# A change to a kernel

A Trainium2 kernel in Tile. Each change is traced through the code before it is run; then its result is given, and at the end why.

## The inputs

From the reference program:

~~~python
D_MODEL = 1024
BATCH = 1
SEQ = 512
DEPTH = 2
CHUNK = 64
HGRN_BLOCK = 16
SB_BLOCK = 128
N_EVEN = (DEPTH + 1) // 2
N_ODD = DEPTH // 2
A_HEADS = 4
A_DK = 128
A_DV = 128
A_QK = A_HEADS * A_DK
A_V = A_HEADS * A_DV
B_HEADS = 4
B_HD = 128
B_WIDTH = B_HEADS * B_HD
P_EVEN = 2 * A_QK + 2 * A_V + 3 * B_WIDTH
MIX_EVEN = A_V + B_WIDTH
C_HEADS = 8
C_DQK = 64
C_DV = 128
C_QK = C_HEADS * C_DQK
C_V = C_HEADS * C_DV
C_CONV = 4
P_ODD = 2 * C_QK + 2 * C_V + 2 * C_HEADS
FFN_DIM = 2816
FFN_CONV = 3
EPS = 1e-6
kernel_name = 'hybrid_hgrn2_stickbreak_mlstm_convglu'
_drawn_inputs = setup_inputs
def setup_inputs(seed: int = 0) -> dict:
    key = jax.random.key(seed)
    ks = jax.random.split(key, 24)
    def nrm(k, shape, scale):
        return jax.random.normal(k, shape, jnp.float32) * scale
    d = D_MODEL
    gate_b = jnp.concatenate([
        nrm(ks[13], (N_ODD, C_HEADS), 0.1),
        jnp.linspace(3.0, 6.0, C_HEADS, dtype=jnp.float32)[None, :] + nrm(ks[14], (N_ODD, C_HEADS), 0.1)], axis=-1)
    return {
        'x': nrm(ks[0], (BATCH, SEQ, d), 1.0),
        'c': nrm(ks[1], (BATCH, d), 1.0),
        'ada_w': nrm(ks[2], (DEPTH, d, 6 * d), 0.5 * d ** -0.5),
        'ada_b': nrm(ks[3], (DEPTH, 6 * d), 0.02),
        'norm_mix_g': 1.0 + nrm(ks[4], (DEPTH, d), 0.02),
        'norm_ffn_g': 1.0 + nrm(ks[5], (DEPTH, d), 0.02),
        'even_w_in': nrm(ks[6], (N_EVEN, d, P_EVEN), d ** -0.5),
        'even_w_out': nrm(ks[7], (N_EVEN, MIX_EVEN, d), MIX_EVEN ** -0.5),
        'hgrn_lb': nrm(ks[8], (N_EVEN, A_QK), 0.5),
        'hgrn_norm_g': 1.0 + nrm(ks[9], (N_EVEN, A_V), 0.02),
        'odd_w_in': nrm(ks[10], (N_ODD, d, P_ODD), d ** -0.5),
        'odd_conv_w': nrm(ks[11], (N_ODD, C_CONV, 2 * C_QK), C_CONV ** -0.5),
        'odd_conv_b': nrm(ks[12], (N_ODD, 2 * C_QK), 0.02),
        'odd_gate_b': gate_b,
        'odd_norm_g': 1.0 + nrm(ks[15], (N_ODD, C_V), 0.02),
        'odd_w_out': nrm(ks[16], (N_ODD, C_V, d), C_V ** -0.5),
        'ffn_w_in': nrm(ks[17], (DEPTH, d, 2 * FFN_DIM), d ** -0.5),
        'ffn_conv_w': nrm(ks[18], (DEPTH, FFN_CONV, FFN_DIM), FFN_CONV ** -0.5),
        'ffn_conv_b': nrm(ks[19], (DEPTH, FFN_DIM), 0.02),
        'ffn_w_out': nrm(ks[20], (DEPTH, FFN_DIM, d), FFN_DIM ** -0.5),
        'final_g': 1.0 + nrm(ks[21], (d,), 0.02),
    }
def setup_inputs(seed=0):
    import zlib
    import numpy as np
    out = dict(_drawn_inputs(seed))
    spreads = {}
    factors = {'norm_mix_g': 6.407,
     'norm_ffn_g': 6.259,
     'hgrn_norm_g': 8.0,
     'odd_conv_b': 64.0,
     'odd_norm_g': 200.0,
     'ffn_conv_b': 8.0,
     'final_g': 20.989}
    for name, (base, spread) in spreads.items():
        noise = np.random.default_rng([zlib.crc32(name.encode()), seed]).standard_normal(out[name].shape)
        drawn = base * np.exp(spread * noise) if base else spread * noise
        out[name] = jnp.asarray(drawn.astype(out[name].dtype))
    for name, factor in factors.items():
        out[name] = (out[name] * factor).astype(out[name].dtype)
    return out
~~~

## The kernel

This version passes the check below. Parts that the changes do not touch are left out, as marked.

~~~python
from contextlib import ExitStack, nullcontext
import concourse.bass as bass
import concourse.tile as tile
from concourse import mybir
from concourse.masks import make_identity
from concourse._compat import with_exitstack
F32 = mybir.dt.float32
F32R = mybir.dt.float32r
U8 = mybir.dt.uint8
AF = mybir.ActivationFunctionType
ALU = mybir.AluOpType
P = 128
D = 1024
T = 512
KD = D // P
NCH = T // P
F = 2816
NF = F // P
EPS = 1e-6
NHA = 4
NHB = 4
NHC = 8
LEVELS = 7
PAR = {}
# ... lines 25 to 30 left out
NPAR = _n
WEIGHTS = ("even_w_in", "even_w_out", "odd_w_in", "odd_w_out", "ffn_w_in", "ffn_w_out")
class Weight:
    def __init__(self, name, index):
        self.name, self.index = name, index
    def __getitem__(self, key):
        rows, cols = key
        return self.name, self.index, rows.start or 0, rows.stop or D, cols.start, cols.stop
class Packer:
    def __init__(self):
        self.sets, self.size = {}, 0
    def place(self, srcs):
        key = tuple(srcs)
        if key not in self.sets:
            n = sum((r1 - r0) // P * (c1 - c0) for _, _, r0, r1, c0, c1 in key)
            self.sets[key] = (self.size, n)
            self.size += P * n
        return self.sets[key]
    def fill(self, flat, arrays):
        for key, (o, n) in self.sets.items():
            to = flat[o:o + P * n].reshape(P, -1, sum(c1 - c0 for *_, c0, c1 in key))
            at = 0
            for name, i, r0, r1, c0, c1 in key:
                to[:, :, at:at + c1 - c0] = arrays[name][i, r0:r1, c0:c1].reshape(-1, P, c1 - c0).transpose(1, 0, 2)
                at += c1 - c0
@with_exitstack
def trunk(ctx: ExitStack, tc: tile.TileContext, packer, xT, par_d, masks_d, adaT, wflat, outT):
    nc = tc.nc
    even_w_in, even_w_out, odd_w_in, odd_w_out, ffn_w_in, ffn_w_out = (
        [Weight(name, i) for i in range(2)] for name in WEIGHTS)
    NW, NR, NS, NQ, NA = 44, 2, 10, 2, 2
    const = ctx.enter_context(tc.tile_pool(name="const", bufs=1))
    work = ctx.enter_context(tc.tile_pool(name="work", bufs=NW))
    rawp = ctx.enter_context(tc.tile_pool(name="rawp", bufs=NR))
    wsp = ctx.enter_context(tc.tile_pool(name="wsp", bufs=NS))
    small = ctx.enter_context(tc.tile_pool(name="small", bufs=4))
    acc = ctx.enter_context(tc.tile_pool(name="acc", bufs=4, space=bass.MemoryType.PSUM))
    mxp = ctx.enter_context(tc.tile_pool(name="mxp", bufs=4, space=bass.MemoryType.PSUM))
    uid = [0]
    def nm(s):
        uid[0] += 1
        return f"{s}_{uid[0]}"
    def wt(name, shape=None, dt=F32):
        t = work.tile([P, 520], dt, tag="w", name=nm(name))
        if shape is None:
            return t[:, 0:T]
        n = 1
        for d in shape[1:]:
            n *= d
        t = t[:shape[0], 0:n]
        return t if len(shape) == 2 else t.rearrange("p (a b) -> p a b", a=shape[1])
    def ps_acc():
        return acc.tile([P, T], F32, tag="acc", name=nm("acc"))
    def ps_mx():
        return mxp.tile([P, T], F32, tag="mx", name=nm("mx"))
    def drain(gen, hooks=None):
        for i, _ in enumerate(gen):
            if hooks and i in hooks:
                hooks[i]()
    pin = tc.keep_in_program_order
    def behind():
        for ins in reversed(nc.cur_bb.bb.instructions):
            if ins.engine == mybir.EngineType.PE:
                return tc.issue_after(ins)
        return nullcontext()
    par = const.tile([P, NPAR], F32, name="par")
    nc.sync.dma_start(par, par_d)
    def pc(name, i=0, n=1):
        o = PAR[name] + i
        return par[:, o:o + n]
    x = [const.tile([P, T], F32, name=f"x{j}") for j in range(KD)]
    for j in range(KD):
        nc.sync.dma_start(x[j], xT[j * P:(j + 1) * P, :])
    masks = const.tile([P, LEVELS, 256], U8, name="masks")
    ident = const.tile([P, P], F32, name="ident")
    make_identity(nc, ident)
    ones1 = const.tile([P, 1], F32, name="ones1")
    nc.vector.memset(ones1, 1.0)
    mhalf = const.tile([P, NCH], F32, name="mhalf")
    nc.gpsimd.memset(mhalf, -0.5)
    eps_t = const.tile([P, 1], F32, name="eps_t")
    nc.gpsimd.memset(eps_t, EPS)
    cs = const.tile([P, KD], F32, name="cs")
    nc.scalar.activation(cs, pc("c", 0, 8), AF.Sigmoid)
    nc.vector.tensor_mul(cs, cs, pc("c", 0, 8))
    csb = const.tile([P, D], F32, name="csb")
# ... lines 117 to 121 left out
    gains = const.tile([P, 12], F32, name="gains")
    nc.gpsimd.tensor_scalar(gains[:, 0:4], pc("hgrn_g", 0, 4), float(P) ** 0.5, None, op0=ALU.mult)
    nc.gpsimd.tensor_scalar(gains[:, 4:12], pc("onorm_g", 0, 8), float(P) ** 0.5, None, op0=ALU.mult)
    mod = const.tile([P, 96], F32, name="mod")
    affA = const.tile([P, 4, KD], F32, name="affA")
    def ada_load(layer, c, tile_):
        r0 = (layer * 48 + c) * P
        nc.sync.dma_start(tile_, adaT[r0:r0 + P, :])
    def ada_column(layer, c, tile_):
        o = layer * 48 + c
        return nc.vector.tensor_tensor_reduce(out=tile_, in0=tile_, in1=csb, scale=1.0, scalar=pc("ada_b", o),
                                       op0=ALU.mult, op1=ALU.add, accum_out=mod[:, o:o + 1])
    def ada_many(layer, chunks):
        for cb in chunks:
            for c in range(cb * 4, cb * 4 + 4):
                r = ada_tile("adaraw")
                ada_load(layer, c, r)
                pin(ada_column(layer, c, r))
                yield 0
    def spread(gen, side, first, every):
        for i, n in enumerate(gen):
            if i >= first and (i - first) % every == 0:
                next(side, None)
            yield n
    def modc(layer, part, j):
        o = layer * 48 + part * 8 + j
        return mod[:, o:o + 1]
    def make_affine(layer, which, j0=0, n=KD):
        g = pc("mix_g" if which == 0 else "ffn_g", layer * 8 + j0, n)
        o = layer * 48 + (1 if which == 0 else 4) * 8 + j0
        i = layer * 2 + which
        return nc.vector.scalar_tensor_tensor(affA[:, i, j0:j0 + n], mod[:, o:o + n], 1.0, g, op0=ALU.add, op1=ALU.mult)
    def load(raw, srcs):
        o, n = packer.place(srcs)
        nc.sync.dma_start(raw, wflat[o:o + P * n].rearrange("(p n) -> p n", p=P))
    def load_blocks(tile_, at, i0, n, add=False):
        o, m = at + i0 * P * T, n * P * T
        eng = nc.gpsimd if add else nc.sync
        eng.dma_start(tile_.rearrange("p (b c) -> p b c", b=n),
                      wflat[o:o + m].rearrange("(b p c) -> p b c", b=n, p=P),
                      **({"accum_op": ALU.add} if add else {}))
    gate = []
    homes = ("raw", "pr", "qw")
    turn = [0, 3]
    def raw_tile(name, n=D, tag=None):
        if n <= T:
            return rawp.tile([P, T], F32, tag="rawq", name=nm(name), bufs=NQ)[:, :n]
        if tag is None:
            tag = homes[turn[0] % turn[1]]
            turn[0] += 1
        return rawp.tile([P, D], F32, tag=tag, name=nm(name))[:, :n]
    def ada_tile(name):
        return rawp.tile([P, D], F32, tag="ada", name=nm(name), bufs=NA)
    def w_tiles(n, name):
        if n <= T:
            return tuple(wsp.tile([P, T], F32R, tag="wq", name=nm(name), bufs=NQ)[:, :n] for _ in range(2))
        return tuple(wsp.tile([P, D], F32R, tag="ws", name=nm(name))[:, :n] for _ in range(2))
    def split_w(src, name):
        hi, lo = w_tiles(src.shape[1], name)
        with tc.issue_after(gate[0]) if gate else nullcontext():
            nc.scalar.copy(hi, src)
        nc.vector.tensor_sub(lo, src, hi.bitcast(F32))
        return hi, lo
    class Split:
        def __init__(self, cols, ku, pieces):
            self.cols, self.ku, self.pieces = cols, ku, pieces
        def get(self, k, sl):
            o = k % self.ku * self.cols
            return tuple(t[:, o + sl.start:o + sl.stop] for t in self.pieces[k // self.ku])
    def load_split(src, kn, cols, name="w"):
        ku = D // cols
        pieces = []
        wname, i, r0, r1, c0, c1 = src
        for k0 in range(0, kn, ku):
            k1 = min(k0 + ku, kn)
            raw = raw_tile(name + "raw", (k1 - k0) * cols)
            load(raw, [(wname, i, r0 + k0 * P, r0 + k1 * P, c0, c1)])
            pieces.append(split_w(raw, name))
        return Split(cols, ku, pieces)
    def split_act(src, name):
        hi = wt(name + "h", dt=F32R)
        lo = wt(name + "l", dt=F32R)
        nc.scalar.copy(hi, src)
        nc.vector.tensor_sub(lo, src, hi.bitcast(F32))
        return hi, lo
    def mm3(out, ah, al, bh, bl, start, stop):
        nc.tensor.matmul(out, ah, bh, start=start, stop=False)
        nc.tensor.matmul(out, ah, bl, start=False, stop=False)
        nc.tensor.matmul(out, al, bh, start=False, stop=stop)
    def fm_piece(w, c0, h, sink, tiles=2, halves=False):
        ws_ = load_split(w[:, c0:c0 + tiles * P], KD, tiles * P)
        pss = [ps_acc() for _ in range(tiles)] if halves else None
        if halves:
            for hf in range(2):
                ts = slice(hf * 256, hf * 256 + 256)
                for s in range(tiles):
                    sl = slice(s * P, (s + 1) * P)
                    for k in range(KD):
                        mm3(pss[s][:, ts], *ws_.get(k, sl), h[k][0][:, ts], h[k][1][:, ts], k == 0, k == KD - 1)
                        yield 1
            for s in range(tiles):
                sink(s, pss[s])
            return
        for s in range(tiles):
            ps = ps_acc()
            sl = slice(s * P, (s + 1) * P)
            for k in range(KD):
                mm3(ps, *ws_.get(k, sl), h[k][0], h[k][1], k == 0, k == KD - 1)
                yield 1
            sink(s, ps)
    def tm_block(w, c0, h, sink):
        ws_ = load_split(w[:, c0:c0 + 512], KD, 512)
        for t in range(NCH):
            ps = ps_acc()
            ts = slice(t * P, (t + 1) * P)
            for k in range(KD):
                wh, wl = ws_.get(k, slice(0, 512))
                ah, al = h[k]
                nc.tensor.matmul(ps, ah[:, ts], wh, start=(k == 0), stop=False)
                nc.tensor.matmul(ps, ah[:, ts], wl, start=False, stop=False)
                nc.tensor.matmul(ps, al[:, ts], wh, start=False, stop=(k == KD - 1))
                yield 1
            sink(t, ps)
    class Stat:
        def __init__(self, t0, n):
            self.t0, self.n, self.count = t0, n, 0
            self.sl = slice(t0, t0 + n)
            self.sum = None
        def add(self, j):
            s = small.tile([P, 256], F32, tag="sq", name=nm("sq"), bufs=3)[:, :self.n]
            nc.scalar.activation(s, x[j][:, self.sl], AF.Square)
            self.count += 1
            if self.count == 1:
                self.sum = s
            elif self.count < KD:
                if self.count == 2:
                    first, self.sum = self.sum, small.tile([P, 256], F32, tag="sqa", name=nm("sqa"), bufs=2)[:, :self.n]
                    nc.vector.tensor_add(self.sum, first, s)
                else:
                    nc.vector.tensor_add(self.sum, self.sum, s)
            else:
                self.last = s
        def ssq(self):
            self.ps = ssq_of((self.sum, self.last), self.n // P)
        def rstd(self):
            return rstd_of(self.ps, self.n // P)
    def ssq_of(parts, nt):
        ps = ps_mx()
        for i, s in enumerate(parts):
            with behind():
                for t in range(nt):
                    nc.tensor.matmul(ps[:, t:t + 1], s[:, t * P:(t + 1) * P], ones1, start=(i == 0 and t == 0),
                                     stop=(i == len(parts) - 1), skip_group_check=True)
        return ps
    def rstd_of(ps, nt):
        v = small.tile([P, NCH], F32, tag="nv", name=nm("nv"))[:, :nt]
        nc.scalar.activation(v, ps[:, 0:nt], AF.Identity, bias=eps_t, scale=1.0 / D)
        r = small.tile([P, NCH], F32, tag="nr", name=nm("nr"))[:, :nt]
        nc.gpsimd.tensor_tensor(r, v, mhalf[:, :nt], op=ALU.pow)
        rb = ps_mx()
        with behind():
            for t in range(nt):
                nc.tensor.transpose(rb[:, t * P:(t + 1) * P], r[:, t:t + 1].to_broadcast([P, P]), ident)
        return rb[:, :nt * P]
    class Handoff:
        last = False
        def __init__(self, layer, which):
            self.layer, self.which = layer, which
            self.h = [None] * KD
            self.full = [None] * KD
            self.st = [None, None]
        def ssq(self, hf):
            if hf == 0:
                make_affine(self.layer, self.which)
            self.st[hf].ssq()
        def mod(self, hf):
            st = self.st[hf]
            modulate(self.layer, self.which, self.h, st.rstd(), st.sl, self.full if self.which else None)
        def hooks(self, hf, i0, i1):
            return {i0: lambda: self.ssq(hf), i1: lambda: self.mod(hf)}
    def modulate(layer, which, h, rb, sl, raws=None):
        i = layer * 2 + which
        n = sl.stop - sl.start
        for j in range(KD):
            if h[j] is None:
                h[j] = (wt("hh", dt=F32R), wt("hl", dt=F32R))
                if raws is not None:
                    raws[j] = wt("hraw")
            hi, lo = h[j][0][:, sl], h[j][1][:, sl]
            t1 = (small.tile([P, 256], F32, tag="t1", name=nm("t1"), bufs=2)[:, :n] if raws is None
                  else raws[j][:, sl])
            nc.vector.scalar_tensor_tensor(t1, x[j][:, sl], affA[:, i, j:j + 1], rb, op0=ALU.mult, op1=ALU.mult)
            sh = modc(layer, 0 if which == 0 else 3, j)
            nc.scalar.activation(hi, t1, AF.Identity, bias=sh)
            nc.vector.scalar_tensor_tensor(lo, t1, sh, hi.bitcast(F32), op0=ALU.add, op1=ALU.subtract)
    def x_update(ps, layer, which, j, sl=slice(0, T)):
        g = modc(layer, 2 if which == 0 else 5, j)
        nc.vector.scalar_tensor_tensor(x[j][:, sl], ps, g, x[j][:, sl], op0=ALU.mult, op1=ALU.add)
    def halves_out(w, row0, kn, acts, layer, which, hand, i0, i1, ksplit=None):
        cols = 512 if kn <= 4 else 256
        nb = cols // P
        n = D // cols
        held = {}
        hooks = hand.hooks(0, i0, i1)
        for hf in range(2):
            st = hand.st[hf] = Stat(hf * 256, 256)
            done = 0
            for cb in (range(n) if hf == 0 else reversed(range(n))):
                if hf == 0 or cb + 3 < n:
                    held[cb] = load_split(w[row0:row0 + kn * P, cb * cols:(cb + 1) * cols], kn, cols)
                pss = [None] * nb
                ranges = [range(kn)]
                if hf == 0 and cb == 0 and ksplit:
                    ranges = [range(ksplit), range(ksplit, kn)]
                for ks_ in ranges:
                    for s in range(nb):
                        if pss[s] is None:
                            pss[s] = ps_acc()[:, :256]
                        ps = pss[s]
                        cl = slice(s * P, (s + 1) * P)
                        for k in ks_:
                            mm3(ps, *held[cb].get(k, cl), acts[k][0][:, st.sl], acts[k][1][:, st.sl],
                                k == 0, k == kn - 1)
                            yield 1
                        if ks_[-1] != kn - 1:
                            continue
                        j = cb * nb + s
                        x_update(ps, layer, which, j, st.sl)
                        st.add(j)
                        if hf == 1 and done in hooks:
                            hooks[done]()
                        done += 1
    def partial_out(w, row0, kn, acts, layer, which):
        for cb in range(2):
            ws_ = load_split(w[row0:row0 + kn * P, cb * 512:(cb + 1) * 512], kn, 512)
            for s in range(4):
                ps = ps_acc()
                cl = slice(s * P, (s + 1) * P)
                for k in range(kn):
                    mm3(ps, *ws_.get(k, cl), acts[k][0], acts[k][1], k == 0, k == kn - 1)
                    yield 1
                x_update(ps, layer, which, cb * 4 + s)
    def head_rstd(ops_list, scales=None):
        ssq = small.tile([P, NCH], F32, tag="hs", name=nm("hs"))
        for t in range(NCH):
            junk = small.tile([P, P], F32, tag="junk", name=nm("junk"), bufs=2)
            if scales is None:
                nc.scalar.activation(junk, ops_list[t], AF.Square, accum_out=ssq[:, t:t + 1])
            else:
                nc.scalar.activation(junk, ops_list[t], AF.Square, scale=scales[:, t:t + 1], accum_out=ssq[:, t:t + 1])
        r = small.tile([P, NCH], F32, tag="hr", name=nm("hr"))
        nc.gpsimd.tensor_scalar(r, ssq, P * EPS, None, op0=ALU.add)
        nc.gpsimd.tensor_tensor(r, r, mhalf, op=ALU.pow)
        return r
# ... lines 376 to 395 left out
    def hgrn_head(hd, q, Q, f, k, va, sgs, out):
        ST = wt("ST", [P, NCH, P])
# ... lines 398 to 405 left out
        for l in range(LEVELS):
# ... lines 407 to 420 left out
            pn = small.tile([P, 256], F32, tag="pb", name=nm("pb"))
# ... lines 422 to 460 left out
        on = wt("on", [P, NCH, P])
# ... lines 462 to 473 left out
    def sb_head(hd, q, k, vb, out):
        sc = float(P) ** -0.5
        AT = [wt("AT") for _ in range(NCH)]
# ... lines 477 to 507 left out
        hi = wt("obh", dt=F32R)
        lo = wt("obl", dt=F32R)
# ... lines 510 to 513 left out
    def even_layer():
# ... lines 515 to 519 left out
        last_keep = [None]
        def keep(dst, i0, name):
            def sink(s, ps):
                dst[i0 + s] = wt(name)
                nc.scalar.copy(dst[i0 + s], ps)
                last_keep[0] = nc.cur_bb.bb.instructions[-1]
            return sink
        ws, aq, xs = {}, {}, {}
        def w_load(k):
            hi, lo = w_tiles(D, "w0")
            raw = ada_tile("wraw")
            rows = slice(k * P, (k + 1) * P)
            load(raw, [w[rows, 3072:3584], w[rows, 2560:3072]])
            ws[k, 0] = hi, lo, raw
        def ada_pair(k):
            aq[k] = raw_tile("adaraw"), raw_tile("adaraw")
            ada_load(0, 8 + k, aq[k][0])
            ada_load(0, k, aq[k][1])
        def scale_of(k):
            pin(ada_column(0, 8 + k, aq[k][0]))
            pin(make_affine(0, 0, k, 1))
        def shift_of(k):
            pin(ada_column(0, k, aq[k][1]))
        def w_hi(k):
            hi, lo, raw = ws[k, 0]
            pin(nc.scalar.copy(hi, raw))
        def w_lo(k):
            hi, lo, raw = ws[k, 0]
            pin(nc.vector.tensor_sub(lo, raw, hi.bitcast(F32)))
        def scaled(k, by):
            xs[k] = wt("xr")
            pin(nc.vector.tensor_mul(xs[k], x[k], by))
        def h_hi(k):
            h[k] = (wt("hh", dt=F32R), wt("hl", dt=F32R))
            a, sh = affA[:, 0, k:k + 1], modc(0, 0, k)
            pin(nc.scalar.activation(h[k][0], xs[k], AF.Identity, bias=sh, scale=a))
            gate[:] = [pin(nc.scalar.activation(xs[k], xs[k], AF.Identity, bias=sh, scale=a)).ins]
        def h_lo(k):
            pin(nc.vector.tensor_sub(h[k][1], xs[k], h[k][0].bitcast(F32)))
        def products(k):
            wh, wl, _ = ws[k, 0]
            for n, (act, wt_) in enumerate(((h[k][0], wh), (h[k][0], wl), (h[k][1], wh))):
                s0, s1 = (k == 0 and n == 0), (k == KD - 1 and n == 2)
                for i in range(NCH):
                    nc.tensor.matmul(vps[i], act[:, i * P:(i + 1) * P], wt_[:, 0:512], start=s0, stop=s1)
                for i in range(NHB):
                    nc.tensor.matmul(kps[i], wt_[:, 512 + i * P:512 + (i + 1) * P], act, start=s0, stop=s1)
# ... lines 567 to 611 left out
        for c in range(NCH):
            nc.gpsimd.tensor_copy(masks[:, :, c * 64:(c + 1) * 64], mraw)
        def f_sink(i0):
            def sink(s, ps):
                j = i0 + s
                ff[j] = f = wt("f")
                k = wt("k")
                nc.scalar.activation(f, ps, AF.Sigmoid)
                nc.scalar.activation(k, ps, AF.Sigmoid, scale=-1.0)
                nc.vector.tensor_scalar(f, f, oml[:, j:j + 1], lb[:, j:j + 1], op0=ALU.mult, op1=ALU.add)
                nc.gpsimd.tensor_scalar(k, k, oml[:, j:j + 1], 0.0, op0=ALU.mult, op1=ALU.add)
                kk[j] = k
            return sink
        def q_sink(i0):
            def sink(s, ps):
                j = i0 + s
                q = wt("q")
                nc.scalar.copy(q, ps)
                Qa[j] = wt("Q")
                nc.vector.tensor_mul(Qa[j], ps, ff[j])
                qa[j] = q
            return sink
        sgs = [None] * 4
        def g_sink(i0):
            def sink(s, ps):
                sg = wt("sg")
                nc.scalar.activation(sg, ps, AF.Sigmoid)
                nc.vector.tensor_mul(sg, sg, ps)
                sgs[i0 + s] = sg
            return sink
        lb = const.tile([P, 4], F32, name="lb")
        oml = const.tile([P, 4], F32, name="oml")
        le = small.tile([P, 4], F32, tag="le", name="le", bufs=1)
        lr = small.tile([P, 4], F32, tag="lr", name="lr", bufs=1)
# ... lines 646 to 674 left out
    def odd_gates(h):
        w = odd_w_in[0]
        graw = small.tile([P, 128], F32, tag="graw", name="graw", bufs=1).rearrange("p (k c) -> p k c", k=KD)
# ... lines 678 to 689 left out
        H = NHC
# ... lines 691 to 707 left out
        A = [wt("A", [H, T]) for _ in range(NCH)]
        base = wt("base", [H, T])
        nc.vector.tensor_sub(base, ig, b)
        M = wt("M", [H, T])
        prev = 0.0
        for ct in range(NCH):
# ... lines 714 to 716 left out
            if ct + 1 < NCH:
                mp = small.tile([H, 1], F32, tag="mp", name=nm("mp"))
# ... lines 719 to 727 left out
    def gate_cols(rows):
        base, A, M, m = rows
        H = NHC
# ... lines 731 to 733 left out
        idh = ident[0:H, 0:H]
        def colT(src):
            nonlocal ncol
            nc.tensor.transpose(cps[:, ncol:ncol + H], src, idh)
            ncol += H
            return ncol - H
# ... lines 740 to 750 left out
        cols = const.tile([P, 144], F32, name="gcols")
# ... lines 752 to 755 left out
    def mlstm_head(hd, qk, va, gates, finish, before=None, pause=0):
# ... lines 757 to 760 left out
        cols, aidx, mo, eo = gates
# ... lines 762 to 770 left out
        W = []
# ... lines 772 to 775 left out
        for kb in range(NCH):
# ... lines 777 to 783 left out
            E = ebuf[kb]
# ... lines 785 to 799 left out
        g = small.tile([P, NCH], F32, tag="g", name=nm("g"))
        nums = []
        for half in range(2):
# ... lines 803 to 814 left out
            nc.vector.reciprocal(gh, gh)
            nums.append(nv)
        yield ML_A
        r = head_rstd([nums[c // 2][:, c % 2, 0:128] for c in range(NCH)], g)
        nc.gpsimd.tensor_mul(r, r, g)
        yield ML_STEP
        for half in range(2):
# ... lines 822 to 830 left out
    def odd_layer(hand):
# ... lines 832 to 836 left out
        def v_sink(cb):
            def sink(t, ps):
                v = wt("vc", [P, 4, 130])
                nc.scalar.copy(v[:, :, 0:128], ps.rearrange("p (a e) -> p a e", a=4))
                nc.gpsimd.memset(v[:, :, 128:129], 1.0)
                va[t][cb] = v
            return sink
        def conv_sink(i0):
            def sink(s, ps):
                j = i0 + s
                cv = wt("cv")
                nc.scalar.activation(cv, ps, AF.Identity, bias=pc("oconv_b", j), scale=pc("oconv_w", 24 + j))
                for tap in range(3):
                    sh = 3 - tap
                    nc.vector.scalar_tensor_tensor(cv[:, sh:], ps[:, :T - sh], pc("oconv_w", tap * 8 + j), cv[:, sh:],
                                                   op0=ALU.mult, op1=ALU.add)
                cvs[j] = cv
            return sink
        def silu(j):
            sg = wt("sg")
            nc.scalar.activation(sg, cvs[j], AF.Sigmoid)
            nc.vector.tensor_mul(cvs[j], cvs[j], sg)
            src = cvs[j]
            parts = []
            low = wt("kl", dt=F32R) if j >= 4 else None
            for i in range(2):
                own, oth = slice(i * 64, i * 64 + 64), slice(64 - i * 64, 128 - i * 64)
                st = wt("stk", dt=F32R)
                nc.scalar.copy(st[own], src[own])
                if j < 4:
                    nc.vector.tensor_sub(st[oth], src[own], st[own].bitcast(F32))
                else:
                    nc.gpsimd.tensor_copy(st[oth], src[own])
                    nc.vector.tensor_sub(low[own], src[own], st[own].bitcast(F32))
                parts.append(st)
            qk[j] = (parts, low)
        def og_sink(i0):
            def sink(s, ps):
                t = wt("og")
                nc.scalar.copy(t, ps)
                ogs[i0 + s] = t
            return sink
        sig = [None] * 8
        def finish(j, yT):
            if sig[j] is None and ogs[j] is not None:
                open_gates(range(j - j % 2, j - j % 2 + 2))
            if sig[j] is None:
                ys[j] = wt("yT")
                nc.scalar.copy(ys[j], yT)
                return
            nc.vector.scalar_tensor_tensor(sig[j], yT, gains[:, 4 + j:5 + j], sig[j], op0=ALU.mult, op1=ALU.mult)
            o[j] = split_act(sig[j], "oc")
        def open_gates(js):
            for j in js:
                if sig[j] is not None:
                    continue
                nc.scalar.activation(ogs[j], ogs[j], AF.Sigmoid)
                sig[j] = ogs[j]
            for j in js:
                if ys[j] is not None and o[j] is None:
                    finish(j, ys[j])
        drain(tm_block(w, 1024, h, v_sink(0)), hand.hooks(1, 8, 12))
        rows = odd_gates(h)
        drain(fm_piece(w, 0, h, conv_sink(0)))
        gates = []
        drain(fm_piece(w, 512, h, conv_sink(4)), {6: lambda: gates.extend(gate_cols(rows))})
        def silus(*js):
            for j in js:
                silu(j)
        silus(0, 4)
        befores = {1: lambda: silus(1, 5), 3: lambda: silus(2, 6), 4: lambda: open_gates(range(4)),
                   5: lambda: silus(3, 7)}
        def cover():
            yield from fm_piece(w, 2048, h, og_sink(0))
            yield from tm_block(w, 1536, h, v_sink(1))
            yield from fm_piece(w, 768, h, conv_sink(6))
            yield from fm_piece(w, 256, h, conv_sink(2))
            yield from fm_piece(w, 2304, h, og_sink(2))
            yield from fm_piece(w, 2560, h, og_sink(4))
            yield from fm_piece(w, 2816, h, og_sink(6))
            yield from partial_out(odd_w_out[0], 0, 4, o[:4], 1, 0)
        cov = spread(cover(), ada_many(1, range(6, 12)), 0, 5)
        def ready(i):
            need = [cvs[i // 2], cvs[4 + i // 2], va[3][i // 4]]
            if i == 3:
                need += [cvs[2], cvs[6]]
            elif i > 3:
                need += cvs + ogs[:4] + [ys[3] if o[3] is None else o[3]]
            return all(n is not None for n in need)
        chains = [(lambda i=i: ready(i),
                   lambda i=i: mlstm_head(i, qk, va, gates, finish, befores.get(i), 4 if i < 2 else 0)) for i in range(NHC)]
        weave(chains, cov)
        drain(cov)
        return o
    ONE = ("X1", "X5", "X6", "X2", "X7", "Y0", "X3", "X4", "Y1")
    ONE_FIRST = ("X1", "X2", "Y0", "X5", "X6", "Y1", "X7", "X3", "X4")
    TWO = ("X1", "Y1", "X2", "Y2", "X5", "Y5", "X6", "Y6", "X3", "X7", "Y7", "Y3", "X4", "Y4")
    LEAD, STAGE = 5, 3
    PAIRS = (False, True)
    class Seven:
        def __init__(self, w, c0, bs, name):
            self.bs, self.name = bs, name
            at = [packer.place([w[k * T:(k + 1) * T, c0 + m * P:c0 + (m + 1) * P]])[0]
                  for m, k in ((0, 1), (0, 0), (1, 0), (1, 1))]
            assert all(b - a == P * T for a, b in zip(at, at[1:]))
            self.at = at[0]
            self.pieces = {}
            self.ps = {}
            self.v = [None, None]
        def stages(self):
            t = self.t = {}
            def start(n, i0, nb):
                t[n] = raw_tile(self.name + "raw", nb * T, {5: "pr", 6: "qw"}.get(n))
                load_blocks(t[n], self.at, i0, nb)
            def add(n, i0):
                load_blocks(t[n], self.at, i0, 2, True)
            return {
                1: [lambda: start(1, 0, 2)],
                5: [lambda: add(5, 2), lambda: start(5, 1, 2)],
                6: [lambda: load_blocks(t[6][:, 0:T], self.at, 3, 1, True), lambda: add(6, 2), lambda: add(6, 1),
                    lambda: start(6, 0, 2)],
                4: [lambda: start(4, 3, 1)],
            }
        def prep(self, n):
            hi, lo = split_w(self.t[n], self.name)
            for i, m in enumerate({1: (2, 1), 5: (7, 5), 6: (3, 6), 4: (4,)}[n]):
                self.pieces[m] = hi[:, i * T:(i + 1) * T], lo[:, i * T:(i + 1) * T]
        def run(self, n):
            r = {1: "a", 6: "a", 7: "a", 4: "a", 5: "b", 3: "b", 2: "c"}[n]
            first = n in (1, 5, 2)
            if first:
                self.ps[r] = (ps_mx() if r == "c" else ps_acc())[:, :256]
            ps = self.ps[r]
            hi, lo = self.pieces.pop(n)
            for kk in range(4):
                ks = slice(kk * P, (kk + 1) * P)
                bh, bl = self.bs[n][kk]
                nc.tensor.matmul(ps, hi[:, ks], bh, start=first and kk == 0, stop=False, skip_group_check=True)
                nc.tensor.matmul(ps, hi[:, ks], bl, start=False, stop=False, skip_group_check=True)
                nc.tensor.matmul(ps, lo[:, ks], bh, start=False, stop=kk == 3, skip_group_check=True)
            a = self.ps["a"]
            if n == 1:
                self.p = wt("pp", [P, 2, 256])
                nc.scalar.copy(self.p[:, 0, :], a)
            elif n == 5:
                nc.scalar.copy(self.p[:, 1, :], ps)
            elif n == 6:
                self.v[0] = self.v[0] if self.v[0] is not None else wt("v")
                nc.scalar.copy(self.v[0][:, 256:512], a)
            elif n == 2:
                self.v[0] = self.v[0] if self.v[0] is not None else wt("v")
                nc.vector.tensor_add(self.v[0][:, 0:256], ps, self.p[:, 0, :])
            elif n == 7:
                self.v[1] = wt("v")
                nc.vector.scalar_tensor_tensor(self.v[1][:, 256:512], a, -1.0, self.p[:, 1, :], op0=ALU.mult,
                                               op1=ALU.subtract)
            elif n == 3:
                nc.vector.tensor_add(self.v[0][:, 256:512], ps, self.v[0][:, 256:512])
            else:
                nc.scalar.activation(self.v[1][:, 0:256], a, AF.Identity, scale=-1.0)
    def ffn(layer, hand, side, out):
        h = hand.h
        w = ffn_w_in[layer]
        wd = ffn_w_out[layer]
        groups = ((0, 4), (4, 4), (8, 4), (12, 4), (16, 2), (18, 4))
        pairs = PAIRS[layer]
        acts = []
        def take(n):
            for _ in range(n):
                next(side, None)
        def act_a(fi, a):
            c0t = wt("cv")
            o = layer * 66
            nc.scalar.activation(c0t, a, AF.Identity, bias=pc("fconv_b", layer * 22 + fi),
                                 scale=pc("fconv_w", o + 44 + fi))
            nc.vector.scalar_tensor_tensor(c0t[:, 1:], a[:, :T - 1], pc("fconv_w", o + 22 + fi),
                                           c0t[:, 1:], op0=ALU.mult, op1=ALU.add)
            nc.vector.scalar_tensor_tensor(c0t[:, 2:], a[:, :T - 2], pc("fconv_w", o + fi),
                                           c0t[:, 2:], op0=ALU.mult, op1=ALU.add)
            return c0t
        def act_g(c0t, g):
            nc.scalar.activation(c0t, c0t, AF.Gelu_apprx_tanh)
            nc.vector.tensor_mul(c0t, c0t, g)
            acts.append(split_act(c0t, "act"))
        def mms(ps, ws_, sl, ts=slice(0, T)):
            for k in range(KD):
                mm3(ps[:, ts], *ws_.get(k, sl), h[k][0][:, ts], h[k][1][:, ts], k == 0, k == KD - 1)
                yield 1
        def first_half(pss, wa, wg):
            for hf in range(2):
                for s in range(2):
                    for ps, ws_ in ((pss[s][0], wa), (pss[s][1], wg)):
                        yield from mms(ps, ws_, slice(s * P, (s + 1) * P), slice(hf * 256, hf * 256 + 256))
        bs = {n: [None] * 4 for n in range(1, 8)}
        nsh = small.tile([P, 4], F32, tag="nsh", name=nm("nsh"), bufs=1)
        dsh = small.tile([P, 4], F32, tag="dsh", name=nm("dsh"), bufs=1)
# ... lines 1033 to 1035 left out
        def tokens_side(kk):
            (h1, l1), (h2, l2) = h[kk], h[kk + 4]
            f1, f2 = hand.full[kk], hand.full[kk + 4]
            uf = wt("tu", [P, 2, 256])
            vf = wt("tv", [P, 2, 256])
            ns = nsh[:, kk:kk + 1]
            nc.vector.tensor_sub(uf[:, 0, :], f1[:, 0:256], f1[:, 256:512])
            nc.vector.scalar_tensor_tensor(uf[:, 1, :], f2[:, 256:512], -1.0, uf[:, 0, :], op0=ALU.mult,
                                           op1=ALU.subtract)
            nc.vector.scalar_tensor_tensor(vf[:, 0, :], f2[:, 256:512], dsh[:, kk:kk + 1], f1[:, 256:512],
                                           op0=ALU.add, op1=ALU.subtract)
            nc.vector.scalar_tensor_tensor(vf[:, 1, :], uf[:, 1, :], -1.0, f2[:, 0:256], op0=ALU.mult,
                                           op1=ALU.subtract)
            uh, u, vh, v = (wt(n, [P, 2, 256], dt=F32R) for n in ("th", "tl", "th", "tl"))
            nc.scalar.copy(uh[:, 0, :], uf[:, 0, :])
            nc.scalar.activation(uh[:, 1, :], uf[:, 1, :], AF.Identity, bias=ns)
            nc.vector.tensor_sub(u[:, 0, :], uf[:, 0, :], uh[:, 0, :].bitcast(F32))
            nc.vector.scalar_tensor_tensor(u[:, 1, :], uf[:, 1, :], ns, uh[:, 1, :].bitcast(F32), op0=ALU.add,
                                           op1=ALU.subtract)
            nc.scalar.copy(vh, vf)
            nc.vector.tensor_sub(v, vf, vh.bitcast(F32))
            for hi, lo, ms in ((uh, u, (5, 6)), (vh, v, (7, 4))):
                for i, n in enumerate(ms):
                    bs[n][kk] = hi[:, i, :], lo[:, i, :]
            bs[1][kk] = h1[:, 0:256], l1[:, 0:256]
            bs[2][kk] = h2[:, 0:256], l2[:, 0:256]
            bs[3][kk] = h2[:, 256:512], l2[:, 256:512]
        for f0 in (0, 2):
# ... lines 1064 to 1068 left out
                for s in range(2):
                    act_g(act_a(s, pss[s][0]), pss[s][1])
            else:
                for s in range(2):
                    sl = slice(s * P, (s + 1) * P)
                    aps = ps_acc()
                    drain(mms(aps, wa, sl))
                    c0t = act_a(f0 + s, aps)
                    gps = ps_acc()
                    drain(mms(gps, wg, sl))
                    act_g(c0t, gps)
        jobs = []
        fetches = []
        turn[1] = 1
        def out_jobs(gi):
            f0, fn = groups[gi]
            cols = 1024 // fn
            for cb in range(D // cols):
                st = {}
                def prep(cb=cb, st=st):
                    st["w"] = load_split(wd[f0 * P:(f0 + fn) * P, cb * cols:(cb + 1) * cols], fn, cols, "wd")
                def run(cb=cb, st=st):
                    for s in range(cols // P):
                        sl = slice(s * P, (s + 1) * P)
                        ps = ps_mx()
                        for k in range(fn):
                            mm3(ps, *st["w"].get(k, sl), *acts[f0 + k], k == 0, k == fn - 1)
                        x_update(ps, layer, 1, cb * (cols // P) + s)
                        if gi > 0:
                            take(1)
                jobs.append((prep, run, None))
        def seven_at(sev, n, j):
            for i, f in enumerate(sev.stages_of[n]):
                fetches.append((j - LEAD - (i + 1) * STAGE, len(fetches), f))
            return lambda: sev.prep(n)
        def set_jobs(fi, outs):
            two = pairs
            sevens = {"X": Seven(w, fi * P, bs, "wa")}
            if two:
                sevens["Y"] = Seven(w, F + fi * P, bs, "wg")
            for sev in sevens.values():
                sev.stages_of = sev.stages()
            st = {}
            def second_prep():
                st["w"] = load_split(w[:, F + fi * P:F + fi * P + 256], 8, 256, "wg")
            def second(i):
                st[i] = ps_acc()
                drain(mms(st[i], st["w"], slice(i * P, (i + 1) * P)))
            def post():
                for s in range(2):
                    act_g(act_a(fi + s, sevens["X"].v[s]), sevens["Y"].v[s] if two else st[s])
            order = TWO if two else ONE_FIRST if fi == 4 else ONE
            out_at = 4 if two else 3
            base = len(jobs)
            pos = {name: i for i, name in enumerate(order)}
            for i, name in enumerate(order):
                if i == out_at and outs is not None:
                    out_jobs(outs)
                n = int(name[1])
                prep = None
                if name[0] in sevens:
                    sev = sevens[name[0]]
                    if n in (1, 5, 6, 4):
                        prep = seven_at(sev, n, len(jobs))
                    run = lambda sev=sev, n=n: sev.run(n)
                else:
                    if n == 0:
                        prep = second_prep
                    run = lambda n=n: second(n)
                jobs.append((prep, run, post if i == len(order) - 1 else None))
        for fi in range(4, NF, 2):
            set_jobs(fi, {4: 0, 8: 1, 12: 2, 16: 3}.get(fi))
        out_jobs(4)
        fetches.sort(key=lambda e: e[:2])
        npr = 0
        def advance(j):
            nonlocal npr
            while fetches and fetches[0][0] <= j:
                fetches.pop(0)[2]()
            while npr < min(j + LEAD, len(jobs)):
                if jobs[npr][0]:
                    jobs[npr][0]()
                npr += 1
        for j, (_, run, post) in enumerate(jobs):
            advance(j)
            if j == 0:
                for kk in range(4):
                    tokens_side(kk)
            run()
            if post:
                post()
        turn[1] = 3
        drain(side)
        drain(halves_out(wd, 18 * P, 4, acts[18:], layer, 1, out, 0, 2))
    HG_STEP, SB_STEP, ML_STEP, HG_T, SB_T, ML_T, ML_A = 2, 2, 3, 5, 2, 3, 4
    o = even_layer()
    hand = Handoff(0, 1)
    drain(halves_out(even_w_out[0], 0, 4, o[:4], 0, 0, hand, 2, 3))
    def side0():
        yield from ada_many(1, range(6))
    nxt = Handoff(1, 0)
    ffn(0, hand, side0(), nxt)
    o = odd_layer(nxt)
    hand = Handoff(1, 1)
    drain(halves_out(odd_w_out[0], 512, 4, o[4:], 1, 0, hand, 1, 3, ksplit=3))
    class Final(Handoff):
        last = True
        def ssq(self, hf):
            self.st[hf].ssq()
        def mod(self, hf):
            st = self.st[hf]
            rb = st.rstd()
            for j0, j1 in ((0, 1), (1, 3), (3, 5), (5, 7), (7, 8)):
                t1 = wt("fin", [P, j1 - j0, st.n])
                for j in range(j0, j1):
                    nc.vector.scalar_tensor_tensor(t1[:, j - j0, :], x[j][:, st.sl], pc("final_g", j), rb,
                                                   op0=ALU.mult, op1=ALU.mult)
                nc.sync.dma_start(outT[j0 * P:j1 * P, st.sl].rearrange("(a p) t -> p a t", p=P), t1)
    fin = Final(0, 0)
    ffn(1, hand, iter(()), fin)
    fin.ssq(1)
    fin.mod(1)
def kernel(**inputs):
# ... lines 1192 to 1197 left out
    def cols(v):
        return _np.ascontiguousarray(v.reshape(-1, P).T)
# ... lines 1200 to 1218 left out
    arrays["adaT"] = _np.ascontiguousarray(a["ada_w"].transpose(0, 2, 1).reshape(-1, D))
    arrays["wflat"] = _np.zeros(sum(a[name].size for name in WEIGHTS), _np.float32)
    packer = Packer()
    nc = _bacc.Bacc("TRN2", target_bir_lowering=False, num_devices=1)
    args = [nc.dram_tensor(k, v.shape, _mybir.dt.from_np(v.dtype), kind="ExternalInput").ap() for k, v in arrays.items()]
    args.append(nc.dram_tensor("outT", (D, T), _mybir.dt.float32, kind="ExternalOutput").ap())
    with _tile.TileContext(nc) as tc:
        trunk(tc, packer, *args)
    packer.fill(arrays["wflat"], a)
    r = _run(nc, [arrays], core_ids=[0])
    return _np.ascontiguousarray(r.results[0]["outT"].T)[None]
~~~

## The check

Each version is built for the chip and then run in the instruction-level simulator with its race detector on. The run must end, and the outputs must be finite and agree with the reference within bounds. A version can fail by a data race, a semaphore race, a deadlock, NaN or inf, wrong values, a read of memory that it has not written, or a refusal by the build. The simulator fills memory that was never written with NaN and refuses most reads of bytes that still belong to an earlier tile. Tile gives a tile its slot at its first write; tiles of one tag take their slots in the order in which the code first writes them, while other ready work may be reordered; a deadlock over slots is found when the kernel is built.

## Change 1, to the kernel above

~~~diff
--- before.py
+++ after.py
@@ -58,7 +58,7 @@
     nc = tc.nc
     even_w_in, even_w_out, odd_w_in, odd_w_out, ffn_w_in, ffn_w_out = (
         [Weight(name, i) for i in range(2)] for name in WEIGHTS)
-    NW, NR, NS, NQ, NA = 44, 2, 10, 2, 2
+    NW, NR, NS, NQ, NX, NA = 45, 4, 10, 2, 2, 2
     const = ctx.enter_context(tc.tile_pool(name="const", bufs=1))
     work = ctx.enter_context(tc.tile_pool(name="work", bufs=NW))
     rawp = ctx.enter_context(tc.tile_pool(name="rawp", bufs=NR))
@@ -154,22 +154,14 @@
     def load(raw, srcs):
         o, n = packer.place(srcs)
         nc.sync.dma_start(raw, wflat[o:o + P * n].rearrange("(p n) -> p n", p=P))
-    def load_blocks(tile_, at, i0, n, add=False):
+    def load_blocks(tile_, at, i0, n):
         o, m = at + i0 * P * T, n * P * T
-        eng = nc.gpsimd if add else nc.sync
-        eng.dma_start(tile_.rearrange("p (b c) -> p b c", b=n),
-                      wflat[o:o + m].rearrange("(b p c) -> p b c", b=n, p=P),
-                      **({"accum_op": ALU.add} if add else {}))
+        nc.sync.dma_start(tile_.rearrange("p (b c) -> p b c", b=n), wflat[o:o + m].rearrange("(b p c) -> p b c", b=n, p=P))
     gate = []
-    homes = ("raw", "pr", "qw")
-    turn = [0, 3]
-    def raw_tile(name, n=D, tag=None):
-        if n <= T:
-            return rawp.tile([P, T], F32, tag="rawq", name=nm(name), bufs=NQ)[:, :n]
-        if tag is None:
-            tag = homes[turn[0] % turn[1]]
-            turn[0] += 1
-        return rawp.tile([P, D], F32, tag=tag, name=nm(name))[:, :n]
+    def raw_tile(name):
+        return rawp.tile([P, D], F32, tag="raw", name=nm(name))
+    def sum_tile(name):
+        return rawp.tile([P, D], F32, tag="sums", name=nm(name), bufs=NX)
     def ada_tile(name):
         return rawp.tile([P, D], F32, tag="ada", name=nm(name), bufs=NA)
     def w_tiles(n, name):
@@ -194,7 +186,7 @@
         wname, i, r0, r1, c0, c1 = src
         for k0 in range(0, kn, ku):
             k1 = min(k0 + ku, kn)
-            raw = raw_tile(name + "raw", (k1 - k0) * cols)
+            raw = raw_tile(name + "raw")[:, :(k1 - k0) * cols]
             load(raw, [(wname, i, r0 + k0 * P, r0 + k1 * P, c0, c1)])
             pieces.append(split_w(raw, name))
         return Split(cols, ku, pieces)
@@ -931,8 +923,8 @@
     ONE = ("X1", "X5", "X6", "X2", "X7", "Y0", "X3", "X4", "Y1")
     ONE_FIRST = ("X1", "X2", "Y0", "X5", "X6", "Y1", "X7", "X3", "X4")
     TWO = ("X1", "Y1", "X2", "Y2", "X5", "Y5", "X6", "Y6", "X3", "X7", "Y7", "Y3", "X4", "Y4")
-    LEAD, STAGE = 5, 3
-    PAIRS = (False, True)
+    LEAD, FETCH = 6, 9
+    BOTH = ((), (8, 12, 16, 20))
     class Seven:
         def __init__(self, w, c0, bs, name):
             self.bs, self.name = bs, name
@@ -943,23 +935,27 @@
             self.pieces = {}
             self.ps = {}
             self.v = [None, None]
-        def stages(self):
-            t = self.t = {}
-            def start(n, i0, nb):
-                t[n] = raw_tile(self.name + "raw", nb * T, {5: "pr", 6: "qw"}.get(n))
-                load_blocks(t[n], self.at, i0, nb)
-            def add(n, i0):
-                load_blocks(t[n], self.at, i0, 2, True)
-            return {
-                1: [lambda: start(1, 0, 2)],
-                5: [lambda: add(5, 2), lambda: start(5, 1, 2)],
-                6: [lambda: load_blocks(t[6][:, 0:T], self.at, 3, 1, True), lambda: add(6, 2), lambda: add(6, 1),
-                    lambda: start(6, 0, 2)],
-                4: [lambda: start(4, 3, 1)],
-            }
+        def fetch(self):
+            self.raw = [raw_tile(self.name + "raw") for _ in range(2)]
+            for i in range(2):
+                load_blocks(self.raw[i], self.at, 2 * i, 2)
         def prep(self, n):
-            hi, lo = split_w(self.t[n], self.name)
-            for i, m in enumerate({1: (2, 1), 5: (7, 5), 6: (3, 6), 4: (4,)}[n]):
+            a12, a11, a21, a22 = (r[:, i:i + T] for r in self.raw for i in (0, T))
+            if n == 1:
+                src, ns = self.raw[0], (2, 1)
+            elif n == 5:
+                src, ns = sum_tile(self.name + "s"), (7, 5)
+                self.s = src[:, T:D]
+                nc.vector.tensor_add(self.s, a21, a22)
+                nc.vector.tensor_add(src[:, 0:T], a11, a21)
+            elif n == 6:
+                src, ns = sum_tile(self.name + "s"), (3, 6)
+                nc.vector.tensor_add(src[:, T:D], self.s, a11)
+                nc.vector.tensor_add(src[:, 0:T], src[:, T:D], a12)
+            else:
+                src, ns = a22, (4,)
+            hi, lo = split_w(src, self.name)
+            for i, m in enumerate(ns):
                 self.pieces[m] = hi[:, i * T:(i + 1) * T], lo[:, i * T:(i + 1) * T]
         def run(self, n):
             r = {1: "a", 6: "a", 7: "a", 4: "a", 5: "b", 3: "b", 2: "c"}[n]
@@ -999,7 +995,6 @@
         w = ffn_w_in[layer]
         wd = ffn_w_out[layer]
         groups = ((0, 4), (4, 4), (8, 4), (12, 4), (16, 2), (18, 4))
-        pairs = PAIRS[layer]
         acts = []
         def take(n):
             for _ in range(n):
@@ -1078,8 +1073,6 @@
                     drain(mms(gps, wg, sl))
                     act_g(c0t, gps)
         jobs = []
-        fetches = []
-        turn[1] = 1
         def out_jobs(gi):
             f0, fn = groups[gi]
             cols = 1024 // fn
@@ -1095,69 +1088,61 @@
                             mm3(ps, *st["w"].get(k, sl), *acts[f0 + k], k == 0, k == fn - 1)
                         x_update(ps, layer, 1, cb * (cols // P) + s)
                         if gi > 0:
-                            take(1)
-                jobs.append((prep, run, None))
-        def seven_at(sev, n, j):
-            for i, f in enumerate(sev.stages_of[n]):
-                fetches.append((j - LEAD - (i + 1) * STAGE, len(fetches), f))
-            return lambda: sev.prep(n)
+                            take(s % 2)
+                jobs.append((None, prep, run, None))
         def set_jobs(fi, outs):
-            two = pairs
+            two = fi in BOTH[layer]
             sevens = {"X": Seven(w, fi * P, bs, "wa")}
             if two:
                 sevens["Y"] = Seven(w, F + fi * P, bs, "wg")
-            for sev in sevens.values():
-                sev.stages_of = sev.stages()
             st = {}
             def second_prep():
                 st["w"] = load_split(w[:, F + fi * P:F + fi * P + 256], 8, 256, "wg")
             def second(i):
                 st[i] = ps_acc()
                 drain(mms(st[i], st["w"], slice(i * P, (i + 1) * P)))
+                take(1)
             def post():
                 for s in range(2):
                     act_g(act_a(fi + s, sevens["X"].v[s]), sevens["Y"].v[s] if two else st[s])
             order = TWO if two else ONE_FIRST if fi == 4 else ONE
             out_at = 4 if two else 3
-            base = len(jobs)
-            pos = {name: i for i, name in enumerate(order)}
             for i, name in enumerate(order):
                 if i == out_at and outs is not None:
                     out_jobs(outs)
                 n = int(name[1])
-                prep = None
+                fetch = prep = None
                 if name[0] in sevens:
                     sev = sevens[name[0]]
+                    if n == 1:
+                        fetch = sev.fetch
                     if n in (1, 5, 6, 4):
-                        prep = seven_at(sev, n, len(jobs))
+                        prep = lambda sev=sev, n=n: sev.prep(n)
                     run = lambda sev=sev, n=n: sev.run(n)
                 else:
                     if n == 0:
                         prep = second_prep
                     run = lambda n=n: second(n)
-                jobs.append((prep, run, post if i == len(order) - 1 else None))
+                jobs.append((fetch, prep, run, post if i == len(order) - 1 else None))
         for fi in range(4, NF, 2):
             set_jobs(fi, {4: 0, 8: 1, 12: 2, 16: 3}.get(fi))
         out_jobs(4)
-        fetches.sort(key=lambda e: e[:2])
-        npr = 0
-        def advance(j):
-            nonlocal npr
-            while fetches and fetches[0][0] <= j:
-                fetches.pop(0)[2]()
+        nf = npr = 0
+        for j, (_, _, run, post) in enumerate(jobs):
+            while nf < min(j + FETCH, len(jobs)):
+                if jobs[nf][0]:
+                    jobs[nf][0]()
+                nf += 1
             while npr < min(j + LEAD, len(jobs)):
-                if jobs[npr][0]:
-                    jobs[npr][0]()
+                if jobs[npr][1]:
+                    jobs[npr][1]()
                 npr += 1
-        for j, (_, run, post) in enumerate(jobs):
-            advance(j)
             if j == 0:
                 for kk in range(4):
                     tokens_side(kk)
             run()
             if post:
                 post()
-        turn[1] = 3
         drain(side)
         drain(halves_out(wd, 18 * P, 4, acts[18:], layer, 1, out, 0, 2))
     HG_STEP, SB_STEP, ML_STEP, HG_T, SB_T, ML_T, ML_A = 2, 2, 3, 5, 2, 3, 4
~~~

### Trace

1. The diff, hunk by hunk.
 - Constants: `NW` goes 44 to 45, `NR` 2 to 4, and `NX` = 2 is new. These touch the tags "w" and "raw", plus a new tag "sums".
 - `load_blocks`: the gpsimd accumulating path goes, and every block load is a plain `nc.sync` DMA.
 - `raw_tile`: the tags "pr", "qw" and "rawq" and the list `turn` go. All raw loads share tag "raw", and `sum_tile` draws from "sums".
 - `load_split`: slices the full raw tile.
 - `PAIRS`, `STAGE` become `BOTH`, `FETCH`; `LEAD` goes 5 to 6.
 - `Seven`: `stages` becomes `fetch` (two raw tiles), and `prep` forms the sums with `nc.vector.tensor_add`.
 - `ffn`: `pairs`, `fetches`, `seven_at` and `advance` go. Jobs become four-tuples, and the side generator is taken at different points.

2. Space. Before, rawp held three D-wide tags × 2 × 4096 B = 24576, "rawq" 2 × 2048 = 4096 and "ada" 8192, in all 36864 B per partition. After, it holds "raw" 4 × 4096 = 16384, "sums" 8192 and "ada" 8192, in all 32768 B. The work pool grows by 520 × 4 = 2080 B. The net is 2016 B less, so the SBUF total does not grow.

3. Names. Does a printed line still use something removed? `turn[1] = 1` and `turn[1] = 3` are both deleted; `seven_at`, `pairs` and `base` have no remaining printed use. `ada_pair` calls `raw_tile("adaraw")` with one argument, which the new signature accepts. Lines 515 to 519 and 567 to 611 are left out, so a call there is not judged.

4. Do the sums compute the same matrices? `place` runs over (m,k) = (0,1),(0,0),(1,0),(1,1), giving blocks b0 to b3. `raw[0]` holds b0,b1 and `raw[1]` holds b2,b3. The comprehension names them a12=b0, a11=b1, a21=b2, a22=b3.
 - Old stage 5 starts with blocks 1,2 and adds blocks 2,3: (b1+b2, b2+b3). New: `src[:, 0:T]` = a11+a21 = b1+b2 and `src[:, T:D]` = b2+b3. These agree.
 - Old stage 6 starts (b0,b1), adds (b1,b2), adds (b2,b3), then adds b3 to the first half: (b0+b1+b2+b3, b1+b2+b3). New: T:D = `self.s`+a11 = b1+b2+b3, and 0:T adds a12. These agree too.
 - n=4 gives a22 = b3, as before.
 The values match, and VectorE may add SBUF fp32 operands.

5. Slots of "raw" in the order `ONE`. The fetch for a set based at job b is issued at j = b-8, before the preps of jobs b-3 onward. The previous set's `raw[0]` was last read by X6's prep (job b-7), and Y0's two raws by job b-4's split. Only the previous `raw[1]` is live, awaiting X4's prep at b-2. Two new tiles plus that one make three of four. The split of a22 needs nothing from the second new tile. Layer 0 has `BOTH[0]` = (), so it uses only `ONE` and `ONE_FIRST`; raw passes there.

6. Slots of "sums" in `ONE`. X5's prep takes S5 in slot 0. X6's prep takes S6 in slot 1 and reads `self.s`, a view of S5. The next set's S5 needs the earlier S5 freed, and its readers (two sums, the split, then X6's add) all precede it. This closes for `ONE`: a single `Seven` never holds more than two.

7. Slots of "ws", ten, so five hi/lo pairs. In `ONE` at the out jobs X1, X5 and X6 are live plus one out piece, four pairs; at Y0, X6 plus two make three. In `TWO`, at Y6, X5, Y5, X6 and Y6 make four. The count fits if splits can proceed.

8. Slots of "sums" in `TWO`. Layer 1 uses it at fi = 8, 12, 16, 20. The order is X1, Y1, X2, Y2, (outs), X5, Y5, X6, Y6, and so on. Preps run in that order, so the tag's tiles are first written as follows:
 - X5's prep writes S5x by `nc.vector.tensor_add(self.s, a21, a22)`: slot 0.
 - Y5's prep writes S5y: slot 1.
 - X6's prep calls `sum_tile` again; its first write is `nc.vector.tensor_add(src[:, T:D], self.s, a11)`, needing a third slot.
 Can slot 0 or slot 1 be free by then? S5x is still to be read through `self.s`, by that very add. S5y is still to be read by Y6's prep, whose own tile comes after X6's in the tag.

9. Is there any way out by reordering? `self.s` is assigned `src[:, T:D]`, a view of the pool tile and not a copy, so S5x cannot be released before X6's add executes. X6's add cannot execute until a slot is released. S5y's last reader is the add in Y6's prep, which writes a fourth sums tile and follows X6's in tag order; even taken first it would need a slot itself. With `bufs=NX` and `NX` = 2 the cycle closes with no timing in it.

10. The other tag in the same set. `fetch` for X and Y takes all four raw slots, with `raw[0]` held until X6's and Y6's preps. At fi = 8 the out jobs at `out_at` = 4 ask for raw tiles before those preps. A raw slot would come free only when a `raw[0]` loses its last reader, and those readers are the preps stuck in step 9. This adds to the same wait.

11. The remaining places. `take(s % 2)` and `take(1)` only redistribute `ada_many`, and `drain(side)` finishes the rest. The removed accumulating DMAs take their read-modify-write ordering with them; the replacing loads each write their own tile once. No earlier fault in building layer 0 appears.

12. Weighing. Values, space and layer 0 hold. In layer 1's first `TWO` set, two sums tiles are live and the third's first write is itself the release of one of them. That holds on every schedule, and a slot deadlock is found when the kernel is built, before any simulation. The forecast is a deadlock at the build.

Verdict before the run: it deadlocks (chance of passing: 3 in 100).

### Result

The version deadlocked.

~~~text
DeadlockException: Deadlock detected!
Tile was_1786_9598 (needed by I-9599, InstTensorTensor from kernel.py::953) is waiting for a slot of tag 'sums' of pool 'rawp' (bufs=2); all of that tag's slots are held by was_1776_9541, wgs_1781_9563.
Tile wg_1804_9758 (needed by I-9760, InstTensorCopy from kernel.py::174) is waiting for a slot of tag 'wq' of pool 'wsp' (bufs=2); all of that tag's slots are held by wa_1802_9741, wa_1803_9742.
Tile waraw_1801_9725 (needed by I-9727, InstDMACopy from kernel.py::159) is waiting for a slot of tag 'raw' of pool 'rawp' (bufs=4); all of that tag's slots are held by waraw_1736_9300, waraw_1800_9724, wgraw_1739_9318, wgraw_1740_9319.
If the tiles on a line above must be live at the same time, raise bufs= for their tag or give some of them another tag.
  line 1210, in kernel: with _tile.TileContext(nc) as tc:
~~~

## Trying a fix

Step 8 found it: the 'sums' line's holders are the two fifth-product sums, `was_1776_9541` and `wgs_1781_9563`, and `was_1786_9598` is X6's. The 'wq' and 'raw' lines follow. Preparing X6 before Y5 needs no third tile, so no SBUF.

~~~diff
--- before.py
+++ after.py
@@ -923,5 +923,5 @@
     ONE = ("X1", "X5", "X6", "X2", "X7", "Y0", "X3", "X4", "Y1")
     ONE_FIRST = ("X1", "X2", "Y0", "X5", "X6", "Y1", "X7", "X3", "X4")
-    TWO = ("X1", "Y1", "X2", "Y2", "X5", "Y5", "X6", "Y6", "X3", "X7", "Y7", "Y3", "X4", "Y4")
+    TWO = ("X1", "Y1", "X2", "Y2", "X5", "X6", "Y5", "Y6", "X3", "X7", "Y7", "Y3", "X4", "Y4")
     LEAD, FETCH = 6, 9
     BOTH = ((), (8, 12, 16, 20))
~~~

X5 and X6 fill both sums slots; X5's split and X6's add free the first for Y5, and X6's split frees the second for Y6. Each half keeps its own order 1, 2, 5, 6, so PSUM sums and values stay. Four weight pairs of five are live and no space is added. The risk left is 'raw', full at the out jobs until the split of `a22` frees a tile, or a later fault this one hid. Chance of passing: 87 in 100.

The patched version passed the check.

The run confirms that two "sums" slots serve layer 1's paired sets once X6 is prepared before Y5, and that the "raw" and "wq" waits were consequences; the patched version was not run on a chip. The patch cures the fault and keeps the change whole. `NX` = 3 with `NW` = 44 would also fit the old space total; it was not run.

## Why change 1 failed

The rule that decides is the stated one for Tile: a tile gets its slot at its first write, and the tiles of one tag are first written in the order of the code. A first write that reads an older tile of its own tag therefore needs a slot beside that tile's, so a slot must be free, or at least one other holder must be releasable without this tile or anything later in the tag. `TWO` put Y5's tile between X5's and X6's, and it could be released only through Y6's.

The kernel before the change had no "sums" tag. Its sums were formed by accumulating DMAs, the fifth product's in a "pr" tile and the sixth's in a "qw" tile, each from the weight blocks alone, so no sum read another sum's tile.

On a chip. The build stops while the instructions are being ordered, so no program exists and nothing reaches a chip.

The trace in hindsight. The forecast was right. Steps 8 and 9 decided it, naming both holders and the blocked add as the message does.

Step 10 is false in "A raw slot would come free only when a `raw[0]` loses its last reader". X's `raw[1]` also frees a slot, once the adds of X5's prep have read it and `split_w` of `a22` has run into "wq". The message bears this out: `wa_1802_9741` and `wa_1803_9742` hold "wq", and the later `waraw_1800_9724` has a slot. The waiting raw tile is `waraw_1801_9725`, no "wd" load. The patched version leaves every "raw" line as it was and passes, so that tag closes no cycle of its own.

The result also settles that layer 0 orders without this stop. Step 6 wrongly lists the "two sums" among the readers of S5: the two adds of X5's prep write it, and its readers are the split and X6's add. The count in that step stands.

To carry over. Count a tag's live tiles at each first write in the code's order, above all where uses of one routine are interleaved. Where every slot is held, at least one holder must be releasable without that first write or anything later in the tag; a holder that the write itself reads is not.
